# A change to a kernel

A Trainium2 kernel in raw Bass for eight cores. Each change is traced through the code before it is run; then its result is given, and at the end why.

## The inputs

From the reference program:

~~~python
D_MODEL = 1024
BATCH = 4
SEQ = 8192
DEPTH = 1
N_META = 16
ATT_HEAD_DIM = 128
ATT_HEADS = D_MODEL // ATT_HEAD_DIM
ATT_WIDTH = ATT_HEADS * ATT_HEAD_DIM
LRU_WIDTH = D_MODEL
LRU_BLOCK_DIM = 64
LRU_BLOCKS = LRU_WIDTH // LRU_BLOCK_DIM
MIX_WIDTH = ATT_WIDTH + LRU_WIDTH
IN_WIDTH = 4 * ATT_WIDTH + 2 * LRU_WIDTH
CONV_WIDTH = 4
LRU_C = 8.0
Q_BLOCK = 128
RMS_EPS = 1e-6
def setup_inputs(seed: int = 0) -> dict:
    key = jax.random.key(seed)
    ks = jax.random.split(key, 16)
    f32 = jnp.float32
    x = jax.random.normal(ks[0], (BATCH, SEQ, D_MODEL), f32)
    meta_tokens = jax.random.normal(ks[1], (N_META, D_MODEL), f32)
    pre_g = 1.0 + 0.02 * jax.random.normal(ks[2], (DEPTH, D_MODEL), f32)
    post_g = 1.0 + 0.02 * jax.random.normal(ks[3], (DEPTH, D_MODEL), f32)
    w_in = jax.random.normal(ks[4], (DEPTH, D_MODEL, IN_WIDTH), f32) * D_MODEL ** -0.5
    w_out = jax.random.normal(ks[5], (DEPTH, MIX_WIDTH, D_MODEL), f32) * MIX_WIDTH ** -0.5
    att_out_g = 1.0 + 0.02 * jax.random.normal(ks[6], (DEPTH, ATT_WIDTH), f32)
    lru_out_g = 1.0 + 0.02 * jax.random.normal(ks[7], (DEPTH, LRU_WIDTH), f32)
    conv_w = jax.random.normal(ks[8], (DEPTH, CONV_WIDTH, LRU_WIDTH), f32) * CONV_WIDTH ** -0.5
    conv_b = 0.1 * jax.random.normal(ks[9], (DEPTH, LRU_WIDTH), f32)
    gate_a_w = jax.random.normal(ks[10], (DEPTH, LRU_BLOCKS, LRU_BLOCK_DIM, LRU_BLOCK_DIM), f32) * LRU_BLOCK_DIM ** -0.5
    gate_a_b = 0.1 * jax.random.normal(ks[11], (DEPTH, LRU_WIDTH), f32)
    gate_x_w = jax.random.normal(ks[12], (DEPTH, LRU_BLOCKS, LRU_BLOCK_DIM, LRU_BLOCK_DIM), f32) * LRU_BLOCK_DIM ** -0.5
    gate_x_b = 0.1 * jax.random.normal(ks[13], (DEPTH, LRU_WIDTH), f32)
    a_c = jax.random.uniform(ks[14], (DEPTH, LRU_WIDTH), f32, 0.9, 0.999)
    a0 = a_c ** (1.0 / LRU_C)
    lru_lambda = jnp.log(a0) - jnp.log1p(-a0)
    return {"x": x, "meta_tokens": meta_tokens, "pre_g": pre_g, "post_g": post_g,
            "w_in": w_in, "w_out": w_out, "att_out_g": att_out_g, "lru_out_g": lru_out_g,
            "conv_w": conv_w, "conv_b": conv_b, "gate_a_w": gate_a_w, "gate_a_b": gate_a_b,
            "gate_x_w": gate_x_w, "gate_x_b": gate_x_b, "lru_lambda": lru_lambda}
~~~

## The kernel

This version passes the check below. Parts that the changes do not touch are left out, as marked.

~~~python
import numpy as np
import ml_dtypes
from contextlib import ExitStack
import concourse.bass as bass
import concourse.mybir as mybir
from concourse.bass_utils import run_bass_kernel_spmd
F32 = mybir.dt.float32
BF16 = mybir.dt.bfloat16
AF = mybir.ActivationFunctionType
ALU = mybir.AluOpType
D = 1024
NCH = 8
H = 8
N_META = 16
EPS = 1e-6
NV = 88
ECAP = float(2 ** 31)
QSCALE = float(1.0 / np.sqrt(128.0))
def build(SEQ):
    NQ = SEQ // 256
    assert NQ % 8 == 0
    NG = NQ // 4
    NBK = 2 * NQ + 1
    TOK = NBK * 128
    MYT = NQ * 128
    tiles = [(b0, min(4, NBK - b0)) for b0 in range(0, NBK, 4)]
    NT = len(tiles)
    nc = bass.Bass("TRN2", target_bir_lowering=False)
    pe, act, dve, pool, sp = nc.tensor, nc.scalar, nc.vector, nc.gpsimd, nc.sync
    def sem(name):
        return nc.alloc_semaphore(name=name)
    xs_d = nc.dram_tensor("xs", [TOK, D], F32, kind="ExternalInput").ap()
    win_d = nc.dram_tensor("w_in", [D, 6 * D], F32, kind="ExternalInput").ap()
    wout_d = nc.dram_tensor("w_out", [2 * D, D], F32, kind="ExternalInput").ap()
    vecs_d = nc.dram_tensor("vecs", [128, NV], F32, kind="ExternalInput").ap()
    pg_d = nc.dram_tensor("pg_bc", [128, D], F32, kind="ExternalInput").ap()
    gw_d = nc.dram_tensor("gatew", [128, 2, NCH, 128], F32, kind="ExternalInput").ap()
    cbf_d = nc.dram_tensor("cbf", [128, 5, 128], BF16, kind="ExternalInput").ap()
    km_d = nc.dram_tensor("kmask", [128, 3], F32, kind="ExternalInput").ap()
    tm_d = nc.dram_tensor("tmask", [128, 256], F32, kind="ExternalInput").ap()
    y_d = nc.dram_tensor("y", [MYT, D], F32, kind="ExternalOutput").ap()
    KTs = nc.dram_tensor("KTs", [H, 128, TOK], BF16).ap()
    Vs = nc.dram_tensor("Vs", [H, TOK, 128], BF16).ap()
    Qs = nc.dram_tensor("Qs", [H, 128, MYT], BF16).ap()
    Gs = nc.dram_tensor("Gs", [H, 128, MYT], BF16).ap()
    Ls = nc.dram_tensor("Ls", [NCH, 128, MYT], BF16).ap()
    win_v = win_d.rearrange("(c p) n -> p c n", p=128)
    wout_v = wout_d.rearrange("(c p) n -> p c n", p=128)
    Hq = nc.dram_tensor("Hq", [128, MYT], BF16).ap()
    prg_d = nc.dram_tensor("prg_bc", [128, D], F32, kind="ExternalInput").ap()
    vecs = nc.alloc_sbuf_tensor("vecs_s", [128, NV], F32)
    der = nc.alloc_sbuf_tensor("der_s", [128, 48], F32)
    cbf = nc.alloc_sbuf_tensor("cbf_s", [128, 5, 128], BF16)
    km = nc.alloc_sbuf_tensor("km_s", [128, 3], F32)
    tm = nc.alloc_sbuf_tensor("tm_s", [128, 256], F32)
    cst = nc.alloc_sbuf_tensor("cst_s", [128, 8], F32)
    onesb = nc.alloc_sbuf_tensor("onesb_s", [128, 2], BF16)
    rl = nc.alloc_sbuf_tensor("rl_s", [128, NQ], F32)
    ra = nc.alloc_sbuf_tensor("ra_s", [128, NQ], F32)
    tmp8 = nc.alloc_sbuf_tensor("tmp8_s", [128, 64], F32)
# ... lines 61 to 63 left out
    def later(par):
        return cbf[:, 3 + par, :]
    nhalf = cst[:, 1:2]
    def agh(h):
        return der[:, 40 + h:41 + h]
    def conv_b(c):
        return vecs[:, 24 + c:25 + c]
    def conv_w(c, j):
        return vecs[:, 56 + c * 4 + j:57 + c * 4 + j]
    def s1(c):
        return der[:, c:c + 1]
    def s2(c):
        return der[:, 8 + c:9 + c]
    def hba(c):
        return der[:, 16 + c:17 + c]
    def hbx(c):
        return der[:, 24 + c:25 + c]
    def lgh(c):
        return der[:, 32 + c:33 + c]
    def my_blocks(b0, nb):
        return [bi for bi in range(nb) if (b0 + bi) % 2 == 0 and (b0 + bi) >= 2]
# ... lines 85 to 88 left out
    def const_sp():
        sp.dma_start(out=vecs[:], in_=vecs_d[:, :]).then_inc(s_ld0, 16)
        sp.dma_start(out=cbf[:], in_=cbf_d[:, :, :]).then_inc(s_ld0, 16)
        sp.dma_start(out=km[:], in_=km_d[:, :]).then_inc(s_ld0, 16)
        sp.dma_start(out=tm[:], in_=tm_d[:, :]).then_inc(s_ld0, 16)
    def const_pool():
        pool.memset(cst[:, 0:1], 1.0).then_inc(s_cst, 1)
        pool.memset(cst[:, 1:2], -0.5).then_inc(s_cst, 1)
        pool.memset(onesb[:], 1.0).then_inc(s_cst, 1)
        pool.wait_ge(s_cst, 3)
    def const_act():
        act.wait_ge(s_ld0, 64)
        act.activation(out=tmp8[:, 0:8], in_=vecs[:, 48:56], func=AF.Exp, scale=-1.0).then_inc(s_tmp8, 1)
        act.wait_ge(s_tmp8, 1)
        act.activation(out=tmp8[:, 8:16], in_=tmp8[:, 0:8], func=AF.Ln, bias=1.0).then_inc(s_tmp8, 1)
    def const_dve():
        dve.wait_ge(s_ld0, 64)
        dve.wait_ge(s_tmp8, 2)
        dve.tensor_scalar(out=der[:, 0:8], in0=tmp8[:, 8:16], scalar1=-4.0, scalar2=None, op0=ALU.mult).then_inc(s_der, 1)
        dve.tensor_scalar(out=der[:, 8:16], in0=tmp8[:, 8:16], scalar1=4.0, scalar2=None, op0=ALU.mult).then_inc(s_der, 1)
        dve.tensor_scalar(out=der[:, 16:32], in0=vecs[:, 32:48], scalar1=0.5, scalar2=None, op0=ALU.mult).then_inc(s_der, 1)
        dve.tensor_scalar(out=der[:, 32:40], in0=vecs[:, 16:24], scalar1=0.5, scalar2=None, op0=ALU.mult).then_inc(s_der, 1)
        dve.tensor_scalar(out=der[:, 40:48], in0=vecs[:, 8:16], scalar1=0.5, scalar2=None, op0=ALU.mult).then_inc(s_der, 1)
# ... lines 112 to 115 left out
    with ExitStack() as es:
        Wb = es.enter_context(nc.sbuf_tensor("Wb", [128, NCH, 6 * D], BF16))
        xt = [es.enter_context(nc.sbuf_tensor(f"xt{i}", [128, D], F32)) for i in range(2)]
        ub = [es.enter_context(nc.sbuf_tensor(f"ub{i}", [128, D], BF16)) for i in range(2)]
        prg = es.enter_context(nc.sbuf_tensor("prg", [128, D], F32))
        GW = es.enter_context(nc.sbuf_tensor("GW", [128, 2, NCH, 128], BF16))
        Dg = es.enter_context(nc.sbuf_tensor("Dg", [128, NCH, 4, 128], BF16))
        ss = es.enter_context(nc.sbuf_tensor("ss", [128, 2, 3], F32))
        uTs = [es.enter_context(nc.sbuf_tensor(f"uT{i}", [128, NCH, 4, 128], BF16)) for i in range(2)]
        kst = [es.enter_context(nc.sbuf_tensor(f"kst{i}", [128, 512], BF16)) for i in range(2)]
        vst = [es.enter_context(nc.sbuf_tensor(f"vst{i}", [128, 4, 128], BF16)) for i in range(2)]
        qst = [es.enter_context(nc.sbuf_tensor(f"qst{i}", [128, 256], BF16)) for i in range(2)]
        gst = [es.enter_context(nc.sbuf_tensor(f"gst{i}", [128, 256], BF16)) for i in range(2)]
        lst = [es.enter_context(nc.sbuf_tensor(f"lst{i}", [128, 256], BF16)) for i in range(2)]
        gar = es.enter_context(nc.sbuf_tensor("gar", [128, 256], F32))
        gt = es.enter_context(nc.sbuf_tensor("gt", [128, 256], F32))
        tgt = es.enter_context(nc.sbuf_tensor("tgt", [128, 256], F32))
        Gsg = es.enter_context(nc.sbuf_tensor("Gsg", [128, 5, 256], F32))
        xlb = es.enter_context(nc.sbuf_tensor("xlb", [128, NCH, 4 + 512], BF16))
        xc = es.enter_context(nc.sbuf_tensor("xc", [128, 512], F32))
        xcb = es.enter_context(nc.sbuf_tensor("xcb", [128, 512], BF16))
        trt = es.enter_context(nc.sbuf_tensor("trt", [128, 512], F32))
        tit = es.enter_context(nc.sbuf_tensor("tit", [128, 512], F32))
        tht = es.enter_context(nc.sbuf_tensor("tht", [128, 512], F32))
        At = es.enter_context(nc.sbuf_tensor("At", [128, 4, 512], F32))
        Vt = es.enter_context(nc.sbuf_tensor("Vt", [128, 4, 512], F32))
        T1 = es.enter_context(nc.sbuf_tensor("T1", [128, 4, 512], F32))
        Hc = [es.enter_context(nc.sbuf_tensor(f"Hc{i}", [128, 512], F32)) for i in range(2)]
        carry = es.enter_context(nc.sbuf_tensor("carry", [128, NCH], F32))
        hs2 = es.enter_context(nc.sbuf_tensor("hs2", [128, 256], F32))
        sqa = [es.enter_context(nc.sbuf_tensor(f"sqa{i}", [128, 256], F32)) for i in range(2)]
        sqs = es.enter_context(nc.sbuf_tensor("sqs", [128, 256], BF16))
        TP = es.enter_context(nc.psum_tensor("TP", [128, NCH, 128], BF16))
        PX = es.enter_context(nc.psum_tensor("PX", [128, 512], F32))
        PK = es.enter_context(nc.psum_tensor("PK", [128, 512], F32))
        PV = es.enter_context(nc.psum_tensor("PV", [128, 512], F32))
        PQ = es.enter_context(nc.psum_tensor("PQ", [128, 512], F32))
        PC = es.enter_context(nc.psum_tensor("PC", [128, 512], F32))
        PR = es.enter_context(nc.psum_tensor("PR", [128, 512], F32))
        PI = es.enter_context(nc.psum_tensor("PI", [128, 512], F32))
# ... lines 156 to 166 left out
        s_uT = sem("uT")
        s_px = sem("px")
        s_pq = sem("pq")
        s_pk = sem("pk")
        s_pga = sem("pga")
        s_pc = sem("pc")
        s_pv = sem("pvf")
        s_pgl = sem("pgl")
        s_pr = sem("pr")
        s_pi = sem("pi")
        s_xlb = sem("xlb")
        s_qev = sem("qev")
# ... lines 179 to 186 left out
        s_gar = sem("gar")
# ... lines 188 to 211 left out
        NS = NT * NCH
        QC, KC, VC, AC, XC, GC = (i * D for i in range(6))
        WORD = [(m, half) for half in range(2) for m in (XC, QC, KC, AC, VC, GC)]
        def weight_group(m, cc):
            return s_wg[WORD.index((m, cc // 4))]
        def tile_of(s):
            ti, cc = divmod(s, NCH)
            b0, nb = tiles[ti]
            mb = my_blocks(b0, nb)
            return ti, cc, b0, nb, mb, len(mb) * 128, (b0 + mb[0] - 2) // 2 * 128
        def v_unit(s):
            ti, cc, b0, nb, mb, QW, q0 = tile_of(s)
            bi, half = cc % 4, cc // 4
            if bi >= nb:
                return None
            return bi, half, 2 * b0 + half * nb + bi
        def next_blocks(s, at):
            ti, cc = divmod(s, NCH)
            if ti + 1 >= NT:
                return []
            return [4 * (ti + 1) + bi for bi in range(tiles[ti + 1][1]) if at[bi] == cc]
        SQ_AT, TR_AT = (0, 1, 3, 5), (1, 2, 4, 6)
        def mine(t, mb, nb):
            if len(mb) == 2:
                return t.rearrange("p (b t) -> p b t", b=4)[:, mb[0]:mb[0] + 3:2, :]
            return t[:, mb[0] * 128:(mb[0] + 1) * 128]
        def packed(t, mb):
            return t.rearrange("p (b t) -> p b t", b=2) if len(mb) == 2 else t
        def front_sp(first, end):
            def x_load(n):
                if n >= 2:
                    sp.wait_ge(s_ub, n - 1)
                sp.dma_start(out=xt[n % 2][:], in_=xs_d[n * 128:(n + 1) * 128, :]).then_inc(s_x[n % 2], 16)
            loaded = tiles[0][1] + 2
            if first == 0:
                sp.dma_start(out=prg[:], in_=prg_d[:, :]).then_inc(s_prg, 16)
                for n in range(loaded):
                    x_load(n)
            for s in range(first, end):
                if s < NS:
                    ti, cc, b0, nb, mb, QW, q0 = tile_of(s)
                    for n in next_blocks(s, SQ_AT):
                        if n + 2 < NBK and n + 2 >= loaded:
                            x_load(n + 2)
                    sp.wait_ge(s_qev, s + 1)
                    sp.dma_start(out=Qs[cc, :, q0:q0 + QW], in_=qst[s % 2][:, :QW]).then_inc(s_qst[s % 2], 16)
                    sp.wait_ge(s_kev, s + 1)
                    sp.dma_start(out=KTs[cc, :, b0 * 128:b0 * 128 + nb * 128],
                                 in_=kst[s % 2][:, :nb * 128]).then_inc(s_kst[s % 2], 16)
                    sp.wait_ge(s_gmul, s + 1)
                    sp.dma_start(out=Gs[cc, :, q0:q0 + QW], in_=gst[s % 2][:, :QW]).then_inc(s_gst[s % 2], 16)
                    unit = v_unit(s)
                    if unit:
                        bi, half, v = unit
                        sp.wait_ge(s_vev, v + 1)
                        sp.dma_start(out=Vs.rearrange("h t d -> t h d")[(b0 + bi) * 128:(b0 + bi + 1) * 128,
                                                                        half * 4:(half + 1) * 4, :],
                                     in_=vst[v % 2][:, :, :]).then_inc(s_vst[v % 2], 16)
                p = s - 4
                if p >= 0:
                    ti, cc, b0, nb, mb, QW, q0 = tile_of(p)
                    sp.wait_ge(s_lst, p + 1)
                    sp.dma_start(out=Ls[cc, :, q0:q0 + QW], in_=lst[p % 2][:, :QW]).then_inc(s_lout[p % 2], 16)
                    if cc == NCH - 1:
                        sp.wait_ge(s_sqs, ti + 1)
                        sp.dma_start(out=Hq[:, q0:q0 + QW], in_=sqs[:, :QW]).then_inc(s_sqo, 16)
        def front_pool():
            for i, (m, half) in enumerate(WORD):
# ... lines 280 to 283 left out
            def norm(n):
                t = ss[:, n % 2, :]
                pool.wait_ge(s_sq, n + 1)
                pool.tensor_scalar(out=t[:, 1:2], in0=t[:, 0:1], scalar1=1.0 / D, scalar2=EPS, op0=ALU.mult,
                                   op1=ALU.add).then_inc(s_ms, 1)
                pool.wait_ge(s_ms, n + 1)
                if n >= 2:
                    pool.wait_ge(s_ub, n - 1)
                pool.tensor_tensor(out=t[:, 2:3], in0=t[:, 1:2], in1=nhalf, op=ALU.pow).then_inc(s_rs, 1)
# ... lines 293 to 297 left out
            for s in range(NS + 4):
                if s < NS:
                    ti, cc, b0, nb, mb, QW, q0 = tile_of(s)
                    TW = nb * 128
# ... lines 302 to 306 left out
                if p >= 0:
                    ti, cc, b0, nb, mb, QW, q0 = tile_of(p)
                    TW = nb * 128
# ... lines 310 to 317 left out
                    else:
                        pool.wait_ge(s_hacc, (NCH - 1) * ti + cc - 1)
                        pool.tensor_tensor(out=packed(hs2[:, :QW], mb), in0=h, in1=h, op=ALU.mult).then_inc(s_h2, 1)
                        pool.wait_ge(s_h2, p + 1)
                        pool.tensor_tensor(out=sqa[ti % 2][:, :QW], in0=sqa[ti % 2][:, :QW], in1=hs2[:, :QW],
                                           op=ALU.add).then_inc(s_hacc, 1)
                    if cc == NCH - 1:
                        pool.wait_ge(s_hacc, (NCH - 1) * (ti + 1))
                        if ti >= 1:
                            pool.wait_ge(s_sqo, 16 * ti)
                        pool.tensor_copy(out=sqs[:, :QW], in_=sqa[ti % 2][:, :QW]).then_inc(s_sqs, 1)
        def front_pe():
            pe.wait_ge(s_ld0, 64)
            def transposes(n):
                pe.wait_ge(s_ub, n + 1)
                if n >= 1:
                    pe.wait_ge(s_uT, n)
                for c in range(NCH):
                    m = pe.transpose(out=TP[:, c, :], in_=ub[n % 2][:, c * 128:(c + 1) * 128], identity=identb)
                m.then_inc(s_tr, 1)
            for n in range(tiles[0][1]):
                transposes(n)
            for s in range(NS):
                ti, cc, b0, nb, mb, QW, q0 = tile_of(s)
                TW = nb * 128
                uT = uTs[ti % 2]
                def wide(m, out):
                    if ti == 0 and cc % 4 == 0:
                        pe.wait_ge(weight_group(m, cc), 16)
                    for c in range(NCH):
                        rhs = uT[:, c, :nb, :].rearrange("p b t -> p (b t)") if nb == 4 else uT[:, c, 0, :]
                        i = pe.matmul(out[:, :TW], lhsT=Wb[:, c, m + cc * 128:m + (cc + 1) * 128], rhs=rhs,
                                      start=c == 0, stop=c == NCH - 1, skip_group_check=True)
                    return i
                def own(m):
                    if ti == 0 and cc % 4 == 0:
                        pe.wait_ge(weight_group(m, cc), 16)
                    for c in range(NCH):
                        rhs = uT[:, c, mb[0]:mb[0] + 3:2, :] if len(mb) == 2 else uT[:, c, mb[0], :]
                        i = pe.matmul(packed(PQ[:, :QW], mb), lhsT=Wb[:, c, m + cc * 128:m + (cc + 1) * 128], rhs=rhs,
                                      start=c == 0, stop=c == NCH - 1, skip_group_check=True)
                    return i
                if cc == 0:
                    pe.wait_ge(s_uT, b0 + nb)
                if s >= 1:
                    pe.wait_ge(s_xlb, s)
                wide(XC, PX).then_inc(s_px, 1)
                if s >= 1:
                    pe.wait_ge(s_glr, s)
                own(QC).then_inc(s_pq, 1)
                if s >= 1:
                    pe.wait_ge(s_kev, s)
                wide(KC, PK).then_inc(s_pk, 1)
                pe.wait_ge(s_qev, s + 1)
                own(AC).then_inc(s_pga, 1)
                pe.wait_ge(s_xlb, s + 1)
                if s == 0:
                    pe.wait_ge(s_zero, 9)
                    pe.wait_ge(s_dg, 32)
                    pe.wait_ge(s_gw, 16)
# ... lines 378 to 393 left out
                        i = pe.matmul(PV[:, :], lhsT=uT[:, c, bi, :], rhs=Wb[:, c, VC + half * 512:VC + (half + 1) * 512],
                                      start=c == 0, stop=c == NCH - 1, skip_group_check=True)
                    i.then_inc(s_pv, 1)
                pe.wait_ge(s_gar, s + 1)
                own(GC).then_inc(s_pgl, 1)
                for n in next_blocks(s, TR_AT):
                    transposes(n)
                pe.wait_ge(s_xcb, s + 1)
# ... lines 402 to 404 left out
                pe.matmul(PR[:, :TW], lhsT=GW[:, 0, cc, :], rhs=xcb[:, :TW], start=True, stop=True,
                          skip_group_check=True).then_inc(s_pr, 1)
                pe.matmul(PI[:, :TW], lhsT=GW[:, 1, cc, :], rhs=xcb[:, :TW], start=True, stop=True,
                          skip_group_check=True).then_inc(s_pi, 1)
        def front_act():
            def squares(n):
                act.wait_ge(s_x[n % 2], 16 * (n // 2 + 1))
                if n >= 2:
                    act.wait_ge(s_tr, n - 1)
                    act.wait_ge(s_rs, n - 1)
                act.activation(out=ub[n % 2][:], in_=xt[n % 2][:], func=AF.Square,
                               accum_out=ss[:, n % 2, 0:1]).then_inc(s_sq, 1)
            def evict(n):
                ti, bi = n // 4, n % 4
                act.wait_ge(s_tr, n + 1)
                if ti >= 2 and bi == 0:
                    act.wait_ge(s_pgl, NCH * (ti - 1))
                act.activation(out=uTs[ti % 2][:, :, bi, :], in_=TP[:, :, :], func=AF.Identity).then_inc(s_uT, 1)
            def roots(b):
                TW = tile_of(4 * b)[3] * 128
                act.wait_ge(s_v3, 4 * (b + 1))
                act.activation(out=Vt[:, :, :TW], in_=Vt[:, :, :TW], func=AF.Sqrt, scale=0.25).then_inc(s_rt, 1)
            for n in range(tiles[0][1]):
                squares(n)
# ... lines 429 to 431 left out
            for s in range(NS + 1):
# ... lines 433 to 436 left out
                TW = nb * 128
                act.wait_ge(s_px, s + 1)
                if ti >= 1:
                    act.wait_ge(s_tail, s - NCH + 1)
                act.activation(out=xlb[:, cc, 4:4 + TW], in_=PX[:, :TW], func=AF.Identity).then_inc(s_xlb, 1)
                act.wait_ge(s_pq, s + 1)
                if s >= 2:
                    act.wait_ge(s_qst[s % 2], 16 * (s // 2))
                act.activation(out=qst[s % 2][:, :QW], in_=PQ[:, :QW], func=AF.Identity, scale=QSCALE).then_inc(s_qev, 1)
                act.wait_ge(s_pk, s + 1)
                if s >= 2:
                    act.wait_ge(s_kst[s % 2], 16 * (s // 2))
                act.activation(out=kst[s % 2][:, :TW], in_=PK[:, :TW], func=AF.Identity).then_inc(s_kev, 1)
                act.wait_ge(s_pga, s + 1)
                if s >= 1:
                    act.wait_ge(s_gmul, s)
                act.activation(out=gar[:, :QW], in_=PQ[:, :QW], func=AF.Identity).then_inc(s_gar, 1)
                if s % 4 == 0 and s >= 4:
                    roots(s // 4 - 1)
                for n in next_blocks(s, SQ_AT):
                    squares(n)
                act.wait_ge(s_gar, s + 1)
                act.activation(out=gt[:, :QW], in_=gar[:, :QW], func=AF.Tanh, scale=0.5).then_inc(s_ga, 1)
                act.wait_ge(s_pgl, s + 1)
                if s >= 5:
                    act.wait_ge(s_lst, s - 4)
                act.activation(out=Gsg[:, s % 5, :QW], in_=PQ[:, :QW], func=AF.Identity).then_inc(s_glr, 1)
                for n in next_blocks(s, TR_AT):
                    evict(n)
                act.wait_ge(s_glr, s + 1)
                if s >= 1:
                    act.wait_ge(s_gsg, s)
                act.activation(out=tgt[:, :QW], in_=Gsg[:, s % 5, :QW], func=AF.Tanh, scale=0.5).then_inc(s_tgl, 1)
                act.wait_ge(s_pr, s + 1)
                if s >= 1:
                    act.wait_ge(s_th, s)
                act.activation(out=trt[:, :TW], in_=PR[:, :TW], func=AF.Tanh, scale=0.5, bias=hba(cc)).then_inc(s_tr2, 1)
                act.wait_ge(s_pi, s + 1)
                if s >= 1:
                    act.wait_ge(s_t1, s)
                act.activation(out=tit[:, :TW], in_=PI[:, :TW], func=AF.Tanh, scale=0.5, bias=hbx(cc)).then_inc(s_ti2, 1)
                act.wait_ge(s_tr2, s + 1)
                if s >= 4:
# ... lines 480 to 482 left out
                if s >= 1:
                    act.wait_ge(s_v3, s)
                act.activation(out=tht[:, :TW], in_=trt[:, :TW], func=AF.Tanh, scale=s2(cc), bias=s2(cc)).then_inc(s_th, 1)
        def front_dve():
            def scaled(n):
                dve.wait_ge(s_rs, n + 1)
                dve.scalar_tensor_tensor(out=ub[n % 2][:], in0=xt[n % 2][:], scalar=ss[:, n % 2, 2:3], in1=prg[:, :],
                                         op0=ALU.mult, op1=ALU.mult).then_inc(s_ub, 1)
# ... lines 491 to 498 left out
            for s in range(NS + 4):
                r = s - 1
                if 0 <= r < NS:
                    ti, cc, b0, nb, mb, QW, q0 = tile_of(r)
                    TW = nb * 128
# ... lines 504 to 522 left out
                if s < NS:
                    ti, cc, b0, nb, mb, QW, q0 = tile_of(s)
                    TW = nb * 128
# ... lines 526 to 580 left out
                if s < NS:
                    dve.wait_ge(s_tgl, s + 1)
                    dve.scalar_tensor_tensor(out=Gsg[:, s % 5, :QW], in0=tgt[:, :QW], scalar=1.0,
                                             in1=Gsg[:, s % 5, :QW], op0=ALU.add, op1=ALU.mult).then_inc(s_gsg, 1)
        front_sp(0, NS - 8)
        front_pool()
# ... lines 587 to 590 left out
        def front_stored(eng):
            for i in range(2):
                eng.wait_ge(s_kst[i], 16 * (NS // 2))
                eng.wait_ge(s_qst[i], 16 * (NS // 2))
                eng.wait_ge(s_gst[i], 16 * (NS // 2))
                eng.wait_ge(s_lout[i], 16 * (NS // 2))
                eng.wait_ge(s_vst[i], 16 * (NV2 // 2))
            eng.wait_ge(s_sqo, 16 * NT)
        def front_ended(eng):
            eng.wait_ge(s_pi, NS)
            eng.wait_ge(s_th, NS)
            eng.wait_ge(s_rt, NS // 4)
            eng.wait_ge(s_lst, NS)
            eng.wait_ge(s_sqs, NT)
            front_stored(eng)
    with ExitStack() as es:
        NCK = 3
        NE, NF, NXB, NL, NR, NW = 6, 2, 2, 3, 3, 3
        E = [es.enter_context(nc.sbuf_tensor(f"E{i}", [128, 2, 512], F32)) for i in range(NE)]
        F = [es.enter_context(nc.sbuf_tensor(f"F{i}", [128, 512], F32)) for i in range(NF)]
        X = [es.enter_context(nc.sbuf_tensor(f"X{i}", [128, 512], F32)) for i in range(NXB)]
        Lb = [es.enter_context(nc.sbuf_tensor(f"Lb{i}", [128, 2, 512], BF16)) for i in range(NL)]
        R = [es.enter_context(nc.sbuf_tensor(f"R{i}", [128, 512], F32)) for i in range(NR)]
        Wt = [es.enter_context(nc.sbuf_tensor(f"Wt{i}", [128, 2, 512], BF16)) for i in range(NW)]
        Kc, Vc, Qg, Gg = [[], []], [[], []], [[], []], [[], []]
        def chunk_memory(a, b):
            Kc[a].append(es.enter_context(nc.sbuf_tensor(f"Kc{a}{b}", [128, 1152], BF16)))
            Vc[a].append(es.enter_context(nc.sbuf_tensor(f"Vc{a}{b}", [128, 9, 128], BF16)))
        def query_memory(a, b):
            Qg[a].append(es.enter_context(nc.sbuf_tensor(f"Qg{a}{b}", [128, 512], BF16)))
            Gg[a].append(es.enter_context(nc.sbuf_tensor(f"Gg{a}{b}", [128, 512], BF16)))
        for a in range(2):
            chunk_memory(a, 1)
            chunk_memory(a, 2)
            query_memory(a, 1)
        sqf = [es.enter_context(nc.sbuf_tensor(f"sqf{i}", [128, 512], F32)) for i in range(2)]
        acc = [es.enter_context(nc.sbuf_tensor(f"acc{i}", [128, 512], F32)) for i in range(2)]
        accb = es.enter_context(nc.sbuf_tensor("accb", [128, 512], BF16))
        attg = [es.enter_context(nc.sbuf_tensor("attg0", [128, H, 512], BF16))]
        lb = [es.enter_context(nc.sbuf_tensor(f"lb{i}", [128, NCH, 128], BF16)) for i in range(2)]
        junk = es.enter_context(nc.sbuf_tensor("junk", [128, D], BF16))
        es.enter_context(nc.sbuf_tensor("gap0", [128, 256], F32))
        for a in range(2):
            chunk_memory(a, 0)
            query_memory(a, 0)
            for kept in (Kc, Vc, Qg, Gg):
                kept[a].insert(0, kept[a].pop())
        es.enter_context(nc.sbuf_tensor("gap1", [128, 768], F32))
        attg.append(es.enter_context(nc.sbuf_tensor("attg1", [128, H, 512], BF16)))
        Wo = es.enter_context(nc.sbuf_tensor("Wo", [128, 16, D], BF16))
        pg = es.enter_context(nc.sbuf_tensor("pg_s", [128, D], F32))
        yt = [es.enter_context(nc.sbuf_tensor(f"yt{i}", [128, D], F32)) for i in range(4)]
        xr = [es.enter_context(nc.sbuf_tensor(f"xr{i}", [128, D], F32)) for i in range(2)]
        with nc.sbuf_tensor("hqb", [128, MYT], BF16) as hqb:
            pass
        xr += [es.enter_context(nc.sbuf_tensor(f"xr{i}", [128, D], F32)) for i in (2, 3)]
        ot = [es.enter_context(nc.sbuf_tensor(f"ot{i}", [128, D], F32)) for i in range(2)]
        ssy = es.enter_context(nc.sbuf_tensor("ssy", [128, 8], F32))
        msa = es.enter_context(nc.sbuf_tensor("msa_s", [128, NQ], F32))
        msl = es.enter_context(nc.sbuf_tensor("msl_s", [128, NQ], F32))
        nh = es.enter_context(nc.sbuf_tensor("nh_s", [128, NQ], F32))
        Z = es.enter_context(nc.psum_tensor("Z", [128, 2, 512], F32))
        C = [es.enter_context(nc.psum_tensor(f"C{i}", [128, 512], F32)) for i in range(2)]
        O = [es.enter_context(nc.psum_tensor(f"O{i}", [128, 512], F32)) for i in range(2)]
        YA = es.enter_context(nc.psum_tensor("YA", [128, 512], F32))
        YL = es.enter_context(nc.psum_tensor("YL", [128, 512], F32))
# ... lines 657 to 678 left out
        s_pg = sem("pg")
# ... lines 680 to 697 left out
        s_ot = sem("ot")
        s_out = [sem(f"out{i}") for i in range(2)]
        streams, chunks, chunk_end = [[], []], [[], []], [[], []]
        for st in range(2):
# ... lines 702 to 712 left out
        NU = u
# ... lines 714 to 717 left out
        for i, it in enumerate(its):
# ... lines 719 to 728 left out
        unit_at = {(it["st"], it["u"]): it for it in its if it["first"]}
        group_at = [min(i for i in range(n) if its[i]["G"] == G) for G in range(NG)] + [n]
        LAG = 8
        NK = n + 4
        GL = NG - 1
        def job(k, back):
            for G in range(GL):
                t = k - back - group_at[G + 1] - LAG
                if 0 <= t < 64:
                    return G, t // 16, t // 8 % 2, t % 8
            return None
        def last_job(k, back):
            t = k - back - group_at[GL] - LAG - 72
            return (GL, t // 16, t // 8 % 2, t % 8) if 0 <= t < 64 else None
        def chunk_loads(st, c):
            return 16 * sum(2 if chunks[st][i][1] == 0 else 1 for i in range(c % NCK, c + 1, NCK))
        def att_sp():
            def chunk(st, c):
                h, m = chunks[st][c]
                b = c % NCK
                t0 = 128 + 1024 * m
                if c >= NCK:
                    sp.wait_ge(s_pv, chunk_end[st][c - NCK] + 1)
                sp.dma_start(out=Kc[st][b][:, 0:1024], in_=KTs[h, :, t0:t0 + 1024]).then_inc(s_kc[st][b], 16)
                sp.dma_start(out=Vc[st][b][:, 0:8, :].rearrange("p (s two) d -> p s (two d)", two=2),
                             in_=Vs[h, t0:t0 + 1024, :].rearrange("(s i two) d -> i s (two d)", i=128,
                                                                  two=2)).then_inc(s_vc[st][b], 16)
                if m == 0:
                    sp.dma_start(out=Kc[st][b][:, 1024:1152], in_=KTs[h, :, 0:128]).then_inc(s_kc[st][b], 16)
                    sp.dma_start(out=Vc[st][b][:, 8, :], in_=Vs[h, 0:128, :]).then_inc(s_vc[st][b], 16)
            def queries(st, u):
                it = unit_at[(st, u)]
                q0 = it["j0"] * 128
                if u >= 2:
                    sp.wait_ge(s_attg, end_of[(st, u - 2)] + 1)
                sp.dma_start(out=Qg[st][u % 2][:], in_=Qs[it["h"], :, q0:q0 + 512]).then_inc(s_qg[st][u % 2], 16)
                sp.dma_start(out=Gg[st][u % 2][:], in_=Gs[it["h"], :, q0:q0 + 512]).then_inc(s_gg[st][u % 2], 16)
            sp.wait_ge(s_ub, NBK)
            sp.wait_ge(s_tr, NBK)
            for i in range(2):
# ... lines 769 to 772 left out
            for st in range(2):
                queries(st, 0)
                chunk(st, 0)
            front_sp(NS - 8, NS + 4)
            sp.wait_ge(s_pi, NS)
            for st in range(2):
                queries(st, 1)
                chunk(st, 1)
            front_ended(sp)
            for k in range(NK):
                if k == 8:
                    sp.dma_start(out=hqb[:], in_=Hq[:, :]).then_inc(s_hq, 16)
                    sp.dma_start(out=pg[:], in_=pg_d[:, :]).then_inc(s_pg, 16)
                if k < n:
                    it = its[k]
                    st = it["st"]
                    if it["cfirst"] and it["c"] + 2 < len(chunks[st]):
                        chunk(st, it["c"] + 2)
                    if it["sb"] == 4 * it["G"] and it["u"] >= 1 and it["u"] + 1 < NU:
                        queries(st, it["u"] + 1)
                now = job(k, -8) or last_job(k, -8)
                if now and now[2] == 0 and now[3] == 0:
                    j = 4 * now[0] + now[1]
                    if j >= 2:
# ... lines 797 to 805 left out
                if now and now[2] == 1 and now[3] == 7:
                    j = 4 * now[0] + now[1]
                    sp.wait_ge(s_ot, j + 1)
                    sp.dma_start(out=y_d[j * 128:(j + 1) * 128, :], in_=ot[j % 2][:]).then_inc(s_out[j % 2], 16)
            for j in range(4 * GL, NQ):
                if j < NQ - 1:
                    sp.wait_ge(s_ot, j + 1)
                else:
                    sp.wait_ge(s_otl, 1)
                sp.dma_start(out=y_d[j * 128:(j + 1) * 128, :], in_=ot[j % 2][:]).then_inc(s_out[j % 2], 16)
            for s in range(2):
                sp.wait_ge(s_out[s], 16 * (NQ // 2))
        def att_pool():
# ... lines 819 to 840 left out
            def root_means(G):
                pool.wait_ge(s_msa, G + 1)
                pool.tensor_tensor(out=ra[:, 4 * G:4 * G + 4], in0=msa[:, 4 * G:4 * G + 4], in1=nh[:, 0:4],
                                   op=ALU.pow).then_inc(s_ra, 1)
            def root_y(j):
                s = j % 2
                pool.wait_ge(s_sy, j + 1)
                if j >= 2:
                    pool.wait_ge(s_on, j - 1)
                pool.tensor_scalar(out=ssy[:, s * 4 + 1:s * 4 + 2], in0=ssy[:, s * 4:s * 4 + 1], scalar1=1.0 / D,
                                   scalar2=EPS, op0=ALU.mult, op1=ALU.add).then_inc(s_my, 1)
                pool.wait_ge(s_my, j + 1)
                pool.tensor_tensor(out=ssy[:, s * 4 + 2:s * 4 + 3], in0=ssy[:, s * 4 + 1:s * 4 + 2], in1=nhalf,
                                   op=ALU.pow).then_inc(s_ry, 1)
            def add_x(j):
                pool.wait_ge(s_on, j + 1)
                pool.wait_ge(s_xr[j % 4], 16 * (j // 4 + 1))
                pool.tensor_tensor(out=ot[j % 2][:], in0=ot[j % 2][:], in1=xr[j % 4][:], op=ALU.add).then_inc(s_ot, 1)
            for k in range(NK):
                if 3 <= k < 35 and k % 2 == 1:
# ... lines 861 to 882 left out
        def att_pe():
            def scores(i):
# ... lines 885 to 891 left out
                    pe.wait_ge(s_e, i)
                if i == 0:
                    pe.wait_ge(s_uT, NBK)
                    pe.wait_ge(s_xlb, NS)
                q = Qg[st][u % 2][:, c0:512]
                if sb < 0:
                    m = pe.matmul(Z[:, 0, :], lhsT=Kc[st][b][:, 1024:1152], rhs=q, start=True, stop=True,
# ... lines 899 to 923 left out
            def rest(i):
                it = its[i]
                c0, st = it["col0"], it["st"]
                if it["last"]:
                    return
                pe.wait_ge(s_r, i + 1)
                for par in range(1 if it["prod"] else 2):
                    m = pe.matmul(C[st][:, c0:512], lhsT=restneg, rhs=Lb[i % NL][:, par, c0:512], start=False, stop=False,
                                  skip_group_check=True)
                m.then_inc(s_rest, 1)
# ... lines 934 to 954 left out
            def group_sums(k):
# ... lines 956 to 958 left out
                G = now[0]
# ... lines 960 to 1060 left out
        def att_act():
            def expz(i):
                it = its[i]
                c0 = it["col0"]
                act.wait_ge(s_z, i + 1)
                if i >= NE:
                    act.wait_ge(s_w, i - NE + 1)
                if it["last"]:
                    act.activation(out=E[i % NE][:, 0, :], in_=Z[:, 0, :], func=AF.Exp).then_inc(s_e, 1)
                else:
                    act.activation(out=E[i % NE][:, :, c0:512], in_=Z[:, :, c0:512], func=AF.Exp).then_inc(s_e, 1)
            def logs(i):
                it = its[i]
# ... lines 1074 to 1076 left out
                if it["prod"]:
                    act.wait_ge(s_xx, nprod[i + 1])
                    act.activation(out=Lb[i % NL][:, 0, :], in_=X[nprod[i] % NXB][:, :], func=AF.Ln).then_inc(s_l, 1)
                    return
                act.wait_ge(s_e, i + 1)
# ... lines 1082 to 1090 left out
            def decay(i):
                it = its[i]
                c0 = it["col0"]
                act.wait_ge(s_tri, i + 1)
                if i >= NR:
                    act.wait_ge(s_w, i - NR + 1)
                act.activation(out=R[i % NR][:, c0:512], in_=C[it["st"]][:, c0:512], func=AF.Exp).then_inc(s_r, 1)
            def square(i):
                it = its[i]
                if not it["last"]:
                    return
                e = nend[i]
                act.wait_ge(s_pv, i + 1)
                if e >= 2:
                    act.wait_ge(s_acc, e - 1)
                act.activation(out=sqf[e % 2][:, :], in_=O[it["st"]][:, :], func=AF.Square).then_inc(s_sqo2, 1)
            def square_y(j):
                s = j % 2
                act.wait_ge(s_y2, 2 * (j + 1))
                if j >= 1:
                    act.wait_ge(s_sy, j)
                if j >= 2:
                    act.wait_ge(s_ry, j - 1)
                act.activation(out=junk[:], in_=yt[j % 4][:], func=AF.Square,
                               accum_out=ssy[:, s * 4:s * 4 + 1]).then_inc(s_sy, 1)
# ... lines 1116 to 1130 left out
            def one_plus(i):
                if not its[i]["prod"]:
                    return
                xi = nprod[i]
                dve.wait_ge(s_e, i + 1)
                if xi >= NF:
                    dve.wait_ge(s_xx, xi - NF + 1)
                dve.tensor_scalar(out=F[xi % NF][:, :], in0=E[i % NE][:, 0, :], scalar1=ECAP, scalar2=1.0,
                                  op0=ALU.min, op1=ALU.add).then_inc(s_f, 1)
            def second_prod(i):
                if not its[i]["prod"]:
                    return
                xi = nprod[i]
                dve.wait_ge(s_f, xi + 1)
                dve.scalar_tensor_tensor(out=E[i % NE][:, 1, :], in0=E[i % NE][:, 1, :], scalar=ECAP,
                                         in1=F[xi % NF][:, :], op0=ALU.min, op1=ALU.mult).then_inc(s_gp, 1)
            def product(i):
                if not its[i]["prod"]:
                    return
                xi = nprod[i]
                dve.wait_ge(s_gp, xi + 1)
                if xi >= NXB:
                    dve.wait_ge(s_l, prod_at[xi - NXB] + 1)
                dve.tensor_tensor(out=X[xi % NXB][:, :], in0=E[i % NE][:, 1, :], in1=F[xi % NF][:, :],
                                  op=ALU.add).then_inc(s_xx, 1)
            def second(i):
                it = its[i]
                if it["last"] or it["prod"]:
                    return
                c0 = it["col0"]
                dve.wait_ge(s_l, i + 1)
                dve.scalar_tensor_tensor(out=E[i % NE][:, 1, c0:512], in0=E[i % NE][:, 0, c0:512], scalar=1.0,
                                         in1=E[i % NE][:, 1, c0:512], op0=ALU.add, op1=ALU.mult).then_inc(s_g, 1)
# ... lines 1164 to 1196 left out
            def means(G):
                if G == 0:
                    dve.wait_ge(s_ssl, 1)
                    dve.tensor_scalar(out=msl[:, :], in0=YA[:, 0:NQ], scalar1=1.0 / D, scalar2=EPS, op0=ALU.mult,
                                      op1=ALU.add).then_inc(s_msl2, 1)
                dve.wait_ge(s_ssa, G + 1)
                dve.tensor_scalar(out=msa[:, 4 * G:4 * G + 4], in0=YL[:, 0:4], scalar1=1.0 / D, scalar2=EPS,
                                  op0=ALU.mult, op1=ALU.add).then_inc(s_msa, 1)
            def normed(j):
                s = j % 2
                dve.wait_ge(s_ry, j + 1)
                if j == 0:
                    dve.wait_ge(s_pg, 16)
                if j >= 2:
                    dve.wait_ge(s_out[s], 16 * (j // 2))
                dve.scalar_tensor_tensor(out=ot[s][:], in0=yt[j % 4][:], scalar=ssy[:, s * 4 + 2:s * 4 + 3], in1=pg[:, :],
                                         op0=ALU.mult, op1=ALU.mult).then_inc(s_on, 1)
# ... lines 1214 to 1294 left out
def host_inputs(x, meta_tokens, pre_g, post_g, w_in, w_out, att_out_g, lru_out_g, conv_w, conv_b,
                gate_a_w, gate_a_b, gate_x_w, gate_x_b, lru_lambda):
    B, SEQ, _ = x.shape
    NQ = SEQ // 256
    NBK = 2 * NQ + 1
    TOK = NBK * 128
    f32 = np.float32
    bf = ml_dtypes.bfloat16
    def pc(v):
        return np.ascontiguousarray(np.asarray(v, f32).reshape(8, 128).T)
# ... lines 1305 to 1331 left out
    for core in range(2 * B):
# ... lines 1333 to 1345 left out
        in_maps.append(dict(xs=xs, w_in=w_in0, w_out=w_out0, vecs=vecs, pg_bc=pg_bc, prg_bc=prg_bc, gatew=gatew, cbf=cbf,
                            kmask=kmask, tmask=tmask))
    return in_maps
_CACHE = {}
def kernel(**inputs):
    x = np.asarray(inputs["x"])
    B, SEQ, _ = x.shape
    NQ = SEQ // 256
# ... lines 1354 to 1359 left out
    for core in range(2 * B):
# ... lines 1361 to 1366 left out
~~~

## The check

Each version is built for the chip and then run in the instruction-level simulator with its race detector on. The run must end, and the outputs must be finite and agree with the reference within bounds. A version can fail by a data race, a semaphore race, a deadlock, NaN or inf, wrong values, a read of memory that it has not written, or a refusal by the build. The simulator fills memory that was never written with NaN and refuses most reads of bytes that still belong to an earlier tile. The race detector takes semaphore waits and drains, with what follows from them, as order. Queue order serves between TensorE's matmuls and transposes, except in the row-tile case below; on another engine it does not order a compute instruction's write after an earlier compute instruction's read, whatever the distance. It also counts as data races, when nothing orders them, two engines on one PSUM bank and 32-partition quadrant, reads included; two matmuls from different row tiles of one tiling mode into one bank and quadrant; and two Pool instructions in which different Q7 cores both read or both write the same 16 partitions, the cores being counted from each operand's start partition. A wait on an engine's compute instruction covers its earlier compute instructions. Most reads of SBUF or PSUM bytes last written under another tensor's name are refused, padding included.

## Change 1, to the kernel above

~~~diff
--- before.py
+++ after.py
@@ -118,10 +118,10 @@
         xt = [es.enter_context(nc.sbuf_tensor(f"xt{i}", [128, D], F32)) for i in range(2)]
         ub = [es.enter_context(nc.sbuf_tensor(f"ub{i}", [128, D], BF16)) for i in range(2)]
         prg = es.enter_context(nc.sbuf_tensor("prg", [128, D], F32))
+        uTs = [es.enter_context(nc.sbuf_tensor(f"uT{i}", [128, NCH, 4, 128], BF16)) for i in (1, 0)][::-1]
         GW = es.enter_context(nc.sbuf_tensor("GW", [128, 2, NCH, 128], BF16))
         Dg = es.enter_context(nc.sbuf_tensor("Dg", [128, NCH, 4, 128], BF16))
         ss = es.enter_context(nc.sbuf_tensor("ss", [128, 2, 3], F32))
-        uTs = [es.enter_context(nc.sbuf_tensor(f"uT{i}", [128, NCH, 4, 128], BF16)) for i in range(2)]
         kst = [es.enter_context(nc.sbuf_tensor(f"kst{i}", [128, 512], BF16)) for i in range(2)]
         vst = [es.enter_context(nc.sbuf_tensor(f"vst{i}", [128, 4, 128], BF16)) for i in range(2)]
         qst = [es.enter_context(nc.sbuf_tensor(f"qst{i}", [128, 256], BF16)) for i in range(2)]
@@ -349,28 +349,27 @@
                         i = pe.matmul(out[:, :TW], lhsT=Wb[:, c, m + cc * 128:m + (cc + 1) * 128], rhs=rhs,
                                       start=c == 0, stop=c == NCH - 1, skip_group_check=True)
                     return i
-                def own(m):
+                def own(m, out):
                     if ti == 0 and cc % 4 == 0:
                         pe.wait_ge(weight_group(m, cc), 16)
                     for c in range(NCH):
                         rhs = uT[:, c, mb[0]:mb[0] + 3:2, :] if len(mb) == 2 else uT[:, c, mb[0], :]
-                        i = pe.matmul(packed(PQ[:, :QW], mb), lhsT=Wb[:, c, m + cc * 128:m + (cc + 1) * 128], rhs=rhs,
+                        i = pe.matmul(packed(out[:, :QW], mb), lhsT=Wb[:, c, m + cc * 128:m + (cc + 1) * 128], rhs=rhs,
                                       start=c == 0, stop=c == NCH - 1, skip_group_check=True)
                     return i
                 if cc == 0:
                     pe.wait_ge(s_uT, b0 + nb)
                 if s >= 1:
-                    pe.wait_ge(s_xlb, s)
+                    pe.wait_ge(s_gar, s)
                 wide(XC, PX).then_inc(s_px, 1)
                 if s >= 1:
                     pe.wait_ge(s_glr, s)
-                own(QC).then_inc(s_pq, 1)
+                own(QC, PQ).then_inc(s_pq, 1)
                 if s >= 1:
                     pe.wait_ge(s_kev, s)
                 wide(KC, PK).then_inc(s_pk, 1)
-                pe.wait_ge(s_qev, s + 1)
-                own(AC).then_inc(s_pga, 1)
                 pe.wait_ge(s_xlb, s + 1)
+                own(AC, PX).then_inc(s_pga, 1)
                 if s == 0:
                     pe.wait_ge(s_zero, 9)
                     pe.wait_ge(s_dg, 32)
@@ -394,8 +393,8 @@
                         i = pe.matmul(PV[:, :], lhsT=uT[:, c, bi, :], rhs=Wb[:, c, VC + half * 512:VC + (half + 1) * 512],
                                       start=c == 0, stop=c == NCH - 1, skip_group_check=True)
                     i.then_inc(s_pv, 1)
-                pe.wait_ge(s_gar, s + 1)
-                own(GC).then_inc(s_pgl, 1)
+                pe.wait_ge(s_qev, s + 1)
+                own(GC, PQ).then_inc(s_pgl, 1)
                 for n in next_blocks(s, TR_AT):
                     transposes(n)
                 pe.wait_ge(s_xcb, s + 1)
@@ -450,7 +449,7 @@
                 act.wait_ge(s_pga, s + 1)
                 if s >= 1:
                     act.wait_ge(s_gmul, s)
-                act.activation(out=gar[:, :QW], in_=PQ[:, :QW], func=AF.Identity).then_inc(s_gar, 1)
+                act.activation(out=gar[:, :QW], in_=PX[:, :QW], func=AF.Identity).then_inc(s_gar, 1)
                 if s % 4 == 0 and s >= 4:
                     roots(s // 4 - 1)
                 for n in next_blocks(s, SQ_AT):
@@ -613,38 +612,39 @@
         R = [es.enter_context(nc.sbuf_tensor(f"R{i}", [128, 512], F32)) for i in range(NR)]
         Wt = [es.enter_context(nc.sbuf_tensor(f"Wt{i}", [128, 2, 512], BF16)) for i in range(NW)]
         Kc, Vc, Qg, Gg = [[], []], [[], []], [[], []], [[], []]
-        def chunk_memory(a, b):
-            Kc[a].append(es.enter_context(nc.sbuf_tensor(f"Kc{a}{b}", [128, 1152], BF16)))
-            Vc[a].append(es.enter_context(nc.sbuf_tensor(f"Vc{a}{b}", [128, 9, 128], BF16)))
-        def query_memory(a, b):
-            Qg[a].append(es.enter_context(nc.sbuf_tensor(f"Qg{a}{b}", [128, 512], BF16)))
-            Gg[a].append(es.enter_context(nc.sbuf_tensor(f"Gg{a}{b}", [128, 512], BF16)))
+        def memory(kept, name, a, shape):
+            kept[a].append(es.enter_context(nc.sbuf_tensor(name, shape, BF16)))
         for a in range(2):
-            chunk_memory(a, 1)
-            chunk_memory(a, 2)
-            query_memory(a, 1)
+            memory(Kc, f"Kc{a}2", a, [128, 1152])
+            memory(Vc, f"Vc{a}2", a, [128, 9, 128])
+            memory(Gg, f"Gg{a}1", a, [128, 512])
         sqf = [es.enter_context(nc.sbuf_tensor(f"sqf{i}", [128, 512], F32)) for i in range(2)]
         acc = [es.enter_context(nc.sbuf_tensor(f"acc{i}", [128, 512], F32)) for i in range(2)]
         accb = es.enter_context(nc.sbuf_tensor("accb", [128, 512], BF16))
         attg = [es.enter_context(nc.sbuf_tensor("attg0", [128, H, 512], BF16))]
         lb = [es.enter_context(nc.sbuf_tensor(f"lb{i}", [128, NCH, 128], BF16)) for i in range(2)]
         junk = es.enter_context(nc.sbuf_tensor("junk", [128, D], BF16))
-        es.enter_context(nc.sbuf_tensor("gap0", [128, 256], F32))
+        pg = es.enter_context(nc.sbuf_tensor("pg_s", [128, D], F32))
+        ot = [es.enter_context(nc.sbuf_tensor(f"ot{i}", [128, D], F32)) for i in range(2)]
         for a in range(2):
-            chunk_memory(a, 0)
-            query_memory(a, 0)
-            for kept in (Kc, Vc, Qg, Gg):
-                kept[a].insert(0, kept[a].pop())
-        es.enter_context(nc.sbuf_tensor("gap1", [128, 768], F32))
+            memory(Kc, f"Kc{a}0", a, [128, 1152])
+            memory(Vc, f"Vc{a}0", a, [128, 9, 128])
+            memory(Qg, f"Qg{a}0", a, [128, 512])
+            memory(Gg, f"Gg{a}0", a, [128, 512])
+        for a in range(2):
+            memory(Kc, f"Kc{a}1", a, [128, 1152])
+            memory(Vc, f"Vc{a}1", a, [128, 9, 128])
+            memory(Qg, f"Qg{a}1", a, [128, 512])
+            Kc[a] = Kc[a][1:] + Kc[a][:1]
+            Vc[a] = Vc[a][1:] + Vc[a][:1]
+            Gg[a] = Gg[a][::-1]
         attg.append(es.enter_context(nc.sbuf_tensor("attg1", [128, H, 512], BF16)))
         Wo = es.enter_context(nc.sbuf_tensor("Wo", [128, 16, D], BF16))
-        pg = es.enter_context(nc.sbuf_tensor("pg_s", [128, D], F32))
         yt = [es.enter_context(nc.sbuf_tensor(f"yt{i}", [128, D], F32)) for i in range(4)]
         xr = [es.enter_context(nc.sbuf_tensor(f"xr{i}", [128, D], F32)) for i in range(2)]
         with nc.sbuf_tensor("hqb", [128, MYT], BF16) as hqb:
             pass
         xr += [es.enter_context(nc.sbuf_tensor(f"xr{i}", [128, D], F32)) for i in (2, 3)]
-        ot = [es.enter_context(nc.sbuf_tensor(f"ot{i}", [128, D], F32)) for i in range(2)]
         ssy = es.enter_context(nc.sbuf_tensor("ssy", [128, 8], F32))
         msa = es.enter_context(nc.sbuf_tensor("msa_s", [128, NQ], F32))
         msl = es.enter_context(nc.sbuf_tensor("msl_s", [128, NQ], F32))
@@ -762,6 +762,9 @@
                 if u >= 2:
                     sp.wait_ge(s_attg, end_of[(st, u - 2)] + 1)
                 sp.dma_start(out=Qg[st][u % 2][:], in_=Qs[it["h"], :, q0:q0 + 512]).then_inc(s_qg[st][u % 2], 16)
+            def gates(st, u):
+                it = unit_at[(st, u)]
+                q0 = it["j0"] * 128
                 sp.dma_start(out=Gg[st][u % 2][:], in_=Gs[it["h"], :, q0:q0 + 512]).then_inc(s_gg[st][u % 2], 16)
             sp.wait_ge(s_ub, NBK)
             sp.wait_ge(s_tr, NBK)
@@ -773,11 +776,15 @@
             for st in range(2):
                 queries(st, 0)
                 chunk(st, 0)
+                gates(st, 0)
+            sp.wait_ge(s_pgl, NS - 8)
+            for st in range(2):
+                queries(st, 1)
+                chunk(st, 1)
             front_sp(NS - 8, NS + 4)
             sp.wait_ge(s_pi, NS)
             for st in range(2):
-                queries(st, 1)
-                chunk(st, 1)
+                gates(st, 1)
             front_ended(sp)
             for k in range(NK):
                 if k == 8:
@@ -790,6 +797,7 @@
                         chunk(st, it["c"] + 2)
                     if it["sb"] == 4 * it["G"] and it["u"] >= 1 and it["u"] + 1 < NU:
                         queries(st, it["u"] + 1)
+                        gates(st, it["u"] + 1)
                 now = job(k, -8) or last_job(k, -8)
                 if now and now[2] == 0 and now[3] == 0:
                     j = 4 * now[0] + now[1]
@@ -892,7 +900,7 @@
                     pe.wait_ge(s_e, i)
                 if i == 0:
                     pe.wait_ge(s_uT, NBK)
-                    pe.wait_ge(s_xlb, NS)
+                    pe.wait_ge(s_gar, NS)
                 q = Qg[st][u % 2][:, c0:512]
                 if sb < 0:
                     m = pe.matmul(Z[:, 0, :], lhsT=Kc[st][b][:, 1024:1152], rhs=q, start=True, stop=True,
~~~

### Trace

1. The diff, in order.
 - `uTs` moves ahead of `GW` in the front stack, allocated in order (1, 0) and reversed, so `uTs[0]` is still `uT0`. This shifts `GW`, `Dg` and `ss`.
 - `own` takes an output. AC goes to `PX` instead of `PQ`. XC waits `s_gar >= s`, AC waits `s_xlb >= s+1`, GC waits `s_qev >= s+1`.
 - The `gar` eviction reads `PX`.
 - The attention memory is reordered: `Kc`, `Vc`, `Qg`, `Gg`, `pg` and `ot` move, and both gaps go.
 - `queries` is split into `queries` and `gates`. Slot-1 queries and chunks are issued earlier, behind `s_pgl >= NS - 8`; `gates(st, 1)` stays behind `s_pi >= NS`.
 - The first `scores` waits `s_gar >= NS` instead of `s_xlb >= NS`.

2. Front layout, bytes per partition from the stack base.
 `Wb` 0–98304, `xt` to 106496, `ub` to 110592, `prg` to 114688, `uT1` to 122880, `uT0` to 131072, `GW` to 135168, `Dg` to 143360, then `ss`. From `kst` on, offsets are the old ones, since the same tensors precede. The front total is unchanged.

3. Attention layout.
 `E` 24576, `F` to 28672, `X` to 32768, `Lb` to 38912, `R` to 45056, `Wt` to 51200. Two times (2304+2304+1024) gives 62464. `sqf` to 66560, `acc` to 70656, `accb` to 71680, `attg0` to 79872, `lb` to 83968, `junk` to 86016, `pg` to 90112, `ot` to 98304: exactly the end of `Wb`.
 The slot-0 buffers take 2 × 6656, to 111616, over `xt`, `ub` and part of `prg`. The slot-1 `Kc`, `Vc`, `Qg` take 2 × 5632, to 122880, over the rest of `prg` and `uT1` exactly. `attg1` lies on `uT0`. `Wo` 131072–163840, `yt` to 180224, `xr0` and `xr1` to 188416, `hqb` and then `xr2`, `xr3` to 196608. The old end, with `ot` last, was 200704, so the space shrinks by 4096.

4. List order. `Kc[a]` is appended 2, 0, 1, and `Kc[a][1:] + Kc[a][:1]` gives 0, 1, 2; `Vc` likewise. `Gg[a]` is appended 1, 0 and reversed to 0, 1. `Qg[a]` is 0, 1. The indices match the slots.

5. Could AC overwrite X values in `PX` before `xlb` takes them?
 At s = 0: XC, `s_px` 1, ACT evicts and sets `s_xlb` 1; PE waits `s_xlb >= 1`, then AC writes columns 0:QW. Block 0 has no query, so QW is 128 in tile 0 (`mb` = [2]). ACT waits `s_pga >= 1` and reads `PX`. At s = 1, XC waits `s_gar >= 1`. At s = 60 it waits 60, at s = 135 it waits 135. Each handover of the bank is ordered both ways. The removed `s_xlb >= s` at XC is redundant: PE already waited for it before AC of s − 1.

6. Is `PQ` still ordered?
 QC waits `s_glr >= s`, after the GC read. GC now waits `s_qev >= s+1`, after the Q read. Only those two groups use `PQ` in the printed lines. Each group starts with `start=c == 0`, so no partial sum is carried between groups in the bank.

7. Could the new waits form a cycle?
 PE's XC of s+1 needs `gar` of s. ACT reaches it after the evictions of PX, PQ and PK, all produced earlier on PE, and after `s_gmul >= s`, which concerns s − 1. Previously GC of s itself waited for `gar` of s, an earlier point, so the new demand is weaker. No cycle arises there.

8. Bank handover to attention. `Z` covers banks 0 and 1, that is `TP` and `PX`. The last reader of `PX` is now the `gar` eviction of s = 135, and `s_gar >= NS` is waited at i = 0; it also covers ACT's earlier `xlb`, `qev` and `kev`. `O[0]` lies on `PQ`, whose last reader, `s_glr`, is unchanged; its wait is among the left-out lines and the change does not touch that relation.

9. May slot 1 be loaded onto `uT1` at that moment?
 With SEQ 8192, NQ = 32, NBK = 65, NT = 17, NS = 136. The last tile, ti = 16, is even and uses `uT0`; any NQ divisible by 8 gives an odd NT. `uT1` is last read in steps 120–127, by wide, own and V matmuls, the last being GC of s = 127. `s_pgl >= 128` is that matmul's increment. The Trainium skill's TensorE page says matmuls complete in program order, so earlier readers are done. The ACT evictions into `uT1` precede those reads through `s_uT`. `prg` is last read by `scaled(64)`, closed by `sp.wait_ge(s_ub, NBK)`.

10. Can SP hang at `s_pgl >= 128`?
 `front_sp(0, 128)` has already waited `s_qev >= 128`, and at s = 127 (cc 7, bi 3, half 1) `v` = 2·60+4+3 = 127 with `s_vev >= 128`. The V matmuls of that step are therefore complete; next on PE come only `s_qev >= 128` and GC. No store SP has yet to issue stands before GC, so the wait ends.

11. Do the early loads read data that has landed?
 DMA queue order does not help here, as the Trainium skill's DMA page says. Unit 1 belongs to group 0, since `group_at` ascends and `attg` gathers eight heads over two streams per group. It therefore reads Q columns 0–511 and blocks 0–8, tiles 0 to 2. SP passed `s_kev >= 128` and `s_qev >= 128`; ACT evicts s = 127 only after `s_kst[1]` and `s_qst[1]` reach 16·63, and s = 126 only after 16·63 on slot 0, so stores up to s = 125 landed. For V the evictor's waits and those after `s_tr` are left out; the slot-0 loads rest on the same ones.

12. `gates(st, 1)` writes `Gg1` inside `Wb`. It follows `sp.wait_ge(s_pi, NS)`, PE's last front instruction, so `Wb` is free. Its Gs source was stored in tiles 0 to 2, before later `gst` reuse. In the loop, `gates` follows `queries` on SP, whose `s_attg` wait covers both buffers.

13. `pg` and `ot` over `Wb`: `pg` is loaded at k = 8, after `front_ended(sp)`. `normed` waits `s_pg >= 16` before the first `ot` write, which inherits that order. `Kc2` and `Vc2` are also loaded only in the k loop.

14. `attg1` over `uT0`: its writers follow attention products, which PE issues after every front matmul and completes in order. `Wo` now reaches the rest of `Gsg` and part of `xlb`. Its load in `att_pool` and the tail copies are partly left out. `front_ended` names closing increments of PE, ACT and Pool plus `s_lst` and the stores, and the old `Wo` already lay on front buffers that needed that. Nothing printed opens a gap.

15. Weighing. No fault follows from the printed lines. The riskiest new access is the slot-1 load onto `uT1` before the front ends; `sp.wait_ge(s_pgl, NS - 8)` closes it, with the last tile on `uT0`. The remaining doubt is in hidden waits around `Wo` and the V stores. The forecast is that the version passes.

Verdict before the run: it passes the check (chance of passing: 86 in 100).

### Result

The version passed the check. It also gave the right result on a Trainium2 chip.

## Why change 1 passed

A near version failed with a data race:

~~~text
PsumBankConflict: PSUM bank conflict (core 0): Activation READ(PQ) and the earlier PE WRITE(PQ) both use PSUM bank 4, partitions 0-31, and nothing orders them: the earlier instruction is PE instruction #64 and engine Activation is only synchronized with PE instructions through #48.
Prior Instruction I-3016 :  PE Matmult out=[dt.float32@PQ_set+256:[[512, 128], [1, 128]]] in=[dt.bfloat16@uT0_set+3840:[[4096, 128], [1, 128]], dt.bfloat16@Wb_set+46080:[[49152, 128], [1, 128]]] start_tensor_calc=False stop_tensor_calc=True tile_size=(128, 128) tile_position=(0, 0)  update:S[pga]++1
[cut]
~~~

From that version to this one (the hunks that bear on the fault; one other is left out):

~~~diff
--- before.py
+++ after.py
@@ -350,25 +350,25 @@
                                       start=c == 0, stop=c == NCH - 1, skip_group_check=True)
                     return i
-                def own(m, o=0, fresh=True):
+                def own(m, out):
                     if ti == 0 and cc % 4 == 0:
                         pe.wait_ge(weight_group(m, cc), 16)
                     for c in range(NCH):
                         rhs = uT[:, c, mb[0]:mb[0] + 3:2, :] if len(mb) == 2 else uT[:, c, mb[0], :]
-                        i = pe.matmul(packed(PQ[:, o:o + QW], mb), lhsT=Wb[:, c, m + cc * 128:m + (cc + 1) * 128],
-                                      rhs=rhs, start=fresh and c == 0, stop=c == NCH - 1, skip_group_check=True)
+                        i = pe.matmul(packed(out[:, :QW], mb), lhsT=Wb[:, c, m + cc * 128:m + (cc + 1) * 128], rhs=rhs,
+                                      start=c == 0, stop=c == NCH - 1, skip_group_check=True)
                     return i
                 if cc == 0:
                     pe.wait_ge(s_uT, b0 + nb)
                 if s >= 1:
-                    pe.wait_ge(s_xlb, s)
+                    pe.wait_ge(s_gar, s)
                 wide(XC, PX).then_inc(s_px, 1)
                 if s >= 1:
                     pe.wait_ge(s_glr, s)
-                own(QC).then_inc(s_pq, 1)
+                own(QC, PQ).then_inc(s_pq, 1)
                 if s >= 1:
                     pe.wait_ge(s_kev, s)
                 wide(KC, PK).then_inc(s_pk, 1)
-                own(AC, 256, fresh=False).then_inc(s_pga, 1)
                 pe.wait_ge(s_xlb, s + 1)
+                own(AC, PX).then_inc(s_pga, 1)
                 if s == 0:
                     pe.wait_ge(s_zero, 9)
@@ -395,6 +395,5 @@
                     i.then_inc(s_pv, 1)
                 pe.wait_ge(s_qev, s + 1)
-                pe.wait_ge(s_gar, s + 1)
-                own(GC).then_inc(s_pgl, 1)
+                own(GC, PQ).then_inc(s_pgl, 1)
                 for n in next_blocks(s, TR_AT):
                     transposes(n)
@@ -451,5 +450,5 @@
                 if s >= 1:
                     act.wait_ge(s_gmul, s)
-                act.activation(out=gar[:, :QW], in_=PQ[:, 256:256 + QW], func=AF.Identity).then_inc(s_gar, 1)
+                act.activation(out=gar[:, :QW], in_=PX[:, :QW], func=AF.Identity).then_inc(s_gar, 1)
                 if s % 4 == 0 and s >= 4:
                     roots(s // 4 - 1)
~~~

The easiest place to break is a PSUM bank that ACT evicts while PE fills it for the next product. The message shows that. PE #64 is the last matmul of `own(AC, 256, fresh=False)` at step 0: 32 transposes, then eight matmuls each for XC, QC, KC and AC. It carries `S[pga]++1` and writes `PQ` from column 256. ACT is synchronized only through #48, the last QC matmul, so the reader is the `qst` eviction behind `act.wait_ge(s_pq, s + 1)`: the `gar` eviction, which also reads `PQ` there, waits for `s_pga`, that is #64 itself. The near version placed no `s_qev` wait before AC.

Disjoint columns do not help: the checker counts one bank and quadrant, and the Trainium skill's PSUM page says any column of the same bank and quadrant collides.

Here AC goes to `PX`, behind `pe.wait_ge(s_xlb, s + 1)`. Its reader `gar` waits `s_pga`, and the next XC waits `pe.wait_ge(s_gar, s)`. `PQ` holds only Q and GC, and `pe.wait_ge(s_qev, s + 1)` stands before GC. In the kernel before the change that wait stood before AC and `s_gar` before GC. By the PSUM page the near version could collide on a chip too, if the two accesses overlap in time (not run).

The trace in hindsight. The forecast was right. Steps 5 and 6 decided it: they order both users of `PX` and both users of `PQ` in each direction, which is what the near version lacked for `PQ`. Steps 11 and 14 rest partly on left-out lines: the unit order, the V stores, the `Wo` load and the writers of `attg1`; step 8 also leaves the `O[0]` wait unseen. The pass settles those doubts for the checked run, and the chip gave the right result.

To carry over. When a product moves to another PSUM bank or another column range of one, list every engine's access to each bank and find a wait for each handover in both directions; disjoint columns order nothing.
